# A change to a kernel

A Trainium2 kernel in raw Bass. Each change is traced through the code before it is run; then its result is given, and at the end why.

## The inputs

From the reference program:

~~~python
D_MODEL = 1024
BATCH = 1
SEQ = 512
DEPTH = 2
CHUNK = 64
EPS = 1e-6
HEAD_DIM = 64
ATTN_WIDTH = D_MODEL // 2
ATTN_HEADS = ATTN_WIDTH // HEAD_DIM
ROPE_DIM = HEAD_DIM // 4
ROPE_THETA = 500000.0
IDX_HEADS = 4
IDX_DIM = 64
IDX_SCALE = (IDX_DIM ** -0.5) * (IDX_HEADS ** -0.5)
TOPK_MAX = 256
QBLOCK = 64
CONV_WIDTH = D_MODEL // 2
CONV_GROUPS = 8
CONV_K = 3
N_BRANCH = 2
MLP_HIDDEN = 4 * D_MODEL
PROJ_SIZES = (ATTN_WIDTH, ATTN_WIDTH, ATTN_WIDTH, IDX_HEADS * IDX_DIM, IDX_DIM, IDX_HEADS,
              CONV_WIDTH, CONV_WIDTH, CONV_WIDTH, N_BRANCH * D_MODEL)
IN_COLS = sum(PROJ_SIZES)
DEPTH_2 = 1
ATTN_WIDTH_2 = D_MODEL // 2
ATTN_HEAD_DIM = 64
N_ATTN_HEADS = ATTN_WIDTH_2 // ATTN_HEAD_DIM
MLSTM_WIDTH = D_MODEL - ATTN_WIDTH_2
N_MLSTM_HEADS = 4
MLSTM_HEAD_DIM = MLSTM_WIDTH // N_MLSTM_HEADS
MLSTM_CHUNK = 64
CONV_WIDTH_2 = 4
DILATED_PATTERNS = ((128, 1), (512, 4), (2048, 16))
ATTN_BLOCK = 128
ATTN_SCALE = ATTN_HEAD_DIM ** -0.5
N_MOD = 6
def setup_inputs(seed=0):
    out = dict(first_inputs(seed))
    for name, value in second_inputs(seed + 1).items():
        if name != "x":
            out[name + "_2"] = value
    return out
def setup_inputs(seed=0):
    import zlib
    import numpy as np
    out = dict(_drawn_inputs(seed))
    spreads = {}
    factors = {'g_mix_2': 5.21,
     'b_conv_2': 64.0,
     'b_igate_2': 64.0,
     'q_norm_g_2': 8.0,
     'k_norm_g_2': 8.0,
     'mlstm_norm_g_2': 22.047,
     'g_ffn_2': 11.193}
    for name, (base, spread) in spreads.items():
        noise = np.random.default_rng([zlib.crc32(name.encode()), seed]).standard_normal(out[name].shape)
        drawn = base * np.exp(spread * noise) if base else spread * noise
        out[name] = __import__('jax').numpy.asarray(drawn.astype(out[name].dtype))
    for name, factor in factors.items():
        out[name] = (out[name] * factor).astype(out[name].dtype)
    return out
~~~

## The kernel

This version passes the check below. Parts that the changes do not touch are left out, as marked.

~~~python
import numpy as np
from contextlib import ExitStack
import concourse.bass as bass
from concourse import mybir
F32 = mybir.dt.float32
F32R = mybir.dt.float32r
ALU = mybir.AluOpType
ACT = mybir.ActivationFunctionType
AX_X = mybir.AxisListType.X
P = 128
S = 512
D = 1024
KT = D // P
LAYERS = 2
HEADS, HD = 8, 64
IDX_HEADS = 4
TOPK = min(256, S // 4)
ATT = HEADS * HD
AT = ATT // P
TT = S // P
MH = 4
CHUNKS = 4
D_FF = 2816
FF_TILES = [8, 8, 6]
EPS = 1e-6
NEG = -1.0e30
# ... lines 27 to 29 left out
ROW, FIRST_FREE = 4 * S, 16512
B_IQ, B_IK, B_Q, B_K, B_V, B_CONV, B_G1, B_YCONV, B_G0, B_YATT, B_MIX, B_MLP = 0, 1, 2, 4, 6, 8, 14, 18, 20, 24, 26, 30
LAYER_BLOCKS = B_MLP + 8 * CHUNKS
C_QA, C_KA, C_VA, C_IF, C_QM, C_KM, C_VM, C_OG, C_OUT, C_FF = 0, 2, 4, 6, 7, 9, 11, 13, 15, 19
HEAD2_SLOTS = [t for t in range(2 * C_IF, 2 * C_OUT) if t != 2 * C_IF + 1]
F_ROW = 32
SECOND_BLOCKS = C_FF + sum(n + 4 for n in FF_TILES)
T_OUT = 2 * C_OUT
# ... lines 38 to 45 stand in the diff
TRI = [0, 128, 384, 768, 1280]
TRT = [0, 512, 896, 1152, 1280]
ROPE_SLOT = [0, 1, 2, 4, 5, 6, 7, 8, 9, 10, 11]
ROPE_GROUPS = ((0, 3), (3, 7), (7, 11))
ROPE_TURN = (5, 9, 13)
# ... lines 51 to 68 left out
def nth(layer, per_layer, k, step=1):
    return layer * (per_layer * step) + k * step + step
def two_blocks(nc, weights, ada, c_rows, consts, rope, tri_bias, mult_bias, tri_mask, layer_params, params, x_in, selectors, out):
    with ExitStack() as ctx:
        def sb(name, shape, dt=F32, scope=ctx):
            return scope.enter_context(nc.sbuf_tensor(name, shape, dt))
        sb("front", [P, (ROW - FIRST_FREE % ROW) // 4])
        x = sb("x", [P, KT, S])
        a_hi = sb("a_hi", [P, KT, S], F32R)
        a_lo = sb("a_lo", [P, KT, S], F32R)
# ... lines 79 to 89 stand in the diff
        mt = sb("mt", [P, S])
        one = ExitStack()
        q = sb("q", [P, AT, S], F32, one)
        k = sb("k", [P, AT, S], F32, one)
        iqk = sb("iqk", [P, 3, S], F32, one)
        pr = sb("pr", [P, TRI[TT]], F32, one)
        pt = sb("pt", [P, TRT[TT]], F32, one)
        one.close()
        two = ExitStack()
        b_hi = sb("b_hi", [P, KT, S], F32R, two)
        b_lo = sb("b_lo", [P, KT, S], F32R, two)
# ... lines 101 to 107 stand in the diff
        sp = sb("sp", [P, SP_N])
        mod = sb("mod", [P, 48])
        gs = sb("gs", [P, 2 * KT])
        ada_s = sb("ada_s", [P, 2])
# ... lines 112 to 120 left out
        next_gain = sb("next_gain", [P, KT])
        shift_parts = sb("shift_parts", [P, KT, 2], F32R)
        shift_sum = sb("shift_sum", [P, 2])
        ps = [ctx.enter_context(nc.psum_tensor(f"ps{b}", [P, S], F32)) for b in range(8)]
        def sem(name):
            return ctx.enter_context(nc.semaphore(name))
# ... lines 127 to 134 left out
        w_loaded = [sem(f"w_loaded{s}") for s in range(2)]
        w_hi_ready = sem("w_hi_ready")
        v_halves = sem("v_halves")
        w_lo_ready = sem("w_lo_ready")
        tile_done = sem("tile_done")
        bank_free = [sem(f"bank_free{b}") for b in range(4)]
# ... lines 141 to 182 left out
        h_ready = sem("h_ready")
        h_hi = sem("h_hi")
# ... lines 185 to 202 left out
        gate_scaled = sem("gate_scaled")
# ... lines 204 to 235 left out
        m_turned = sem("m_turned")
        m_out = sem("m_out")
        m_hi = sem("m_hi")
        m_split = sem("m_split")
# ... lines 240 to 245 stand in the diff
            return t[:, slot, :].rearrange("p (k c) -> p k c", k=deep)[:, kt, c0:c0 + n]
        rot_m, ident, ones, half = (kc[:, c:c + P] for c in (K_ROT, K_ID, K_ONES, K_HALF))
        iq, ik = iqk[:, 0:2, :], iqk[:, 2:3, :]
        pr2 = iqk[:, :, :].rearrange("p a b -> p (a b)")[:, 0:TRI[TT]]
        probs, turned_probs = (pr, pr2), (pt, pr)
        acc = yc[:, KT - 1, :]
# ... lines 252 to 254 left out
        c_row, *ada_p = (yc[:, c:c + 2, :].rearrange("p a b -> p (a b)") for c in (0, 2, 4))
        mv_end = TT * MH * (P + 2)
        mv = yc_all[:, 0:mv_end].rearrange("p (t h c) -> p t h c", t=TT, h=MH)
        mq, mk = yc_all[:, mv_end:].rearrange("p (h t) -> p h t", h=MH), g[:, 0:4, :]
        og = [cs_rope[:, 0, :], mt[:, :], iq[:, 0, :], iq[:, 1, :]]
        tri = cs_rope[:, 1, 0:P]
        sel, iw_rows = mrows[:, 0, :], mrows[0:MH, 1, :]
        row_a, row_b, row_e, row_g = g[0:MH, 6, :], g[0:MH, 7, :], mrows[0:MH, 1, :], rms[0:MH, :]
        row_parts, sel_parts = (b_hi[0:F_ROW + MH, e, :] for e in range(2))
# ... lines 264 to 268 left out
        gained_acc, gain_sq = yc[:, KT - 2, :], qcol[:, 2, 0:KT]
        m_bank, m_pr = (ps[3][:, :], ps[2][:, :], ps[7][:, :], ps[7][:, :]), (bias, pr)
        num_bank = [ps[b][:, 0:2 * (P + 2)].rearrange("p (t c) -> p t c", t=2) for b in (3, 2)]
        rope_tiles = [iq[:, 0, :], iq[:, 1, :], ik[:, 0, :], *(q[:, i, :] for i in range(AT)), *(k[:, i, :] for i in range(AT))]
        rope_group = [g[:, 4, :], g[:, 5, :], g[:, 6, :]]
        def rotary(r, e):
# ... lines 275 to 280 stand in the diff
        @block.sync
        def _(sync):
            for e in range(4):
                piece = slice(e * BLK // 4, (e + 1) * BLK // 4)
                sync.dma_start(w_raw[:, 0, piece], weights[0][:, piece]
                               ).then_inc(w0_loaded[e] if e < 3 else w_loaded[0], 16)
                if e == 0:
                    for n in range(2):
                        sync.dma_start(x[:, n, :], x_in[n * P:(n + 1) * P]).then_inc((x_first, x_loaded[0])[n], 16)
                else:
                    sync.dma_start(x[:, 2 * e:2 * e + 2, :], x_in[2 * e * P:2 * (e + 1) * P].rearrange(
                        "(n p) t -> p n t", p=P)).then_inc(x_loaded[e], 16)
# ... lines 293 to 305 stand in the diff
            sync.wait_ge(stored, 16 * KT)
        @block.gpsimd
        def _(pool):
            def low_piece(s, e):
                piece = slice(e * BLK // 4, (e + 1) * BLK // 4)
                nc.gpsimd.tensor_tensor(w_lo[:, s, piece], w_raw[:, s, piece], f32(w_hi[:, s, piece]), ALU.subtract
                                        ).then_inc(w_lo_ready, 1)
            for s in range(2):
                for e in range(4):
                    pool.wait_ge(first_hi, 4 * s + e + 1)
                    low_piece(s, e)
            def split(n, s):
# ... lines 318 to 327 stand in the diff
                waited = set()
                def low(kt, deep=KT):
                    part = kt * 4 // deep
                    if part not in waited:
                        waited.add(part)
                        pe.wait_ge(w_lo_ready, nth(L, 4 * LAYER_BLOCKS, first + part))
                return low
            def product(o, s, deep, depth, c0, m, hi, lo, low, tiles=1, between=None, at=5):
                for kt in range(depth):
                    low(kt, deep)
                    if between is not None and kt == at:
                        between()
                    wh, wl = wcols(w_hi, s, deep, kt, c0, m), wcols(w_lo, s, deep, kt, c0, m)
                    nc.tensor.matmul(o, wh, hi(kt), start=kt == 0, stop=False)
                    nc.tensor.matmul(o, wh, lo(kt), start=False, stop=False)
                    last = nc.tensor.matmul(o, wl, hi(kt), start=False, stop=kt == depth - 1)
                last.then_inc(tile_done, tiles)
            def tile(L, t, s, deep, c0, hi, lo, low, m=P, depth=None, uses=None, tiles=1, between=None, at=5):
                pe.wait_ge(bank_free[t % 4], nth(L, LAYER_TILES // 4, t // 4 if uses is None else uses))
                product(ps[t % 4][0:m, :], s, deep, depth or deep, c0, m,
                        lambda kt: hi[:, kt, :], lambda kt: lo[:, kt, :], low, tiles, between, at)
            def tile_pair(o, s, src, ready, low, depth=KT, deep=None):
                for kt in range(depth):
                    ready(kt)
                    low(kt, deep or depth)
                    for u in range(len(o)):
# ... lines 354 to 357 left out
                        if kt == depth - 1:
                            last.then_inc(tile_done, 1)
            def high_first(o, s, hi_ready, lo_ready, count, low):
                for kt in range(KT):
                    low(kt)
                    pe.wait_ge(hi_ready, count(kt))
# ... lines 364 to 367 left out
                    pe.wait_ge(lo_ready, count(kt))
                    for u in range(2):
                        last = nc.tensor.matmul(o[u], parts[u][0], a_lo[:, kt, :], start=False, stop=kt == KT - 1)
                        if kt == KT - 1:
                            last.then_inc(tile_done, 1)
            def token_tiles(L, t, s, tokens, half, low, uses):
                for tt in tokens:
# ... lines 375 to 385 left out
                    if half == 1:
                        last.then_inc(tile_done, 1)
# ... lines 388 to 658 left out
            def m_maxima(h):
                if h == 0:
                    pe.wait_ge(row_split, 1)
                if h < 2:
                    b = (3, 2)[h]
                    pe.wait_ge(bank_free[b], nth(L, LAYER_TILES // 4, SECOND_BANKS[:T_OUT].count(b)))
# ... lines 665 to 668 left out
            for j in range(C_OUT):
# ... lines 670 to 674 left out
                if j == 1:
                    for u in range(2):
                        pe.wait_ge(bank_free[t + u], nth(L, LAYER_TILES // 4, BANK_USES[t + u]))
# ... lines 678 to 731 left out
            def attended(n):
# ... lines 733 to 735 left out
                pe.wait_ge(bank_free[n % 2], nth(L, LAYER_TILES // 4, BANK_USES[t]))
# ... lines 737 to 757 left out
            for n in range(4):
                pe.wait_ge(bank_free[n], nth(L, LAYER_TILES // 4, BANK_USES[T_OUT + KT + n]))
            tile_pair([ps[n][:, :] for n in range(4)], (C_OUT + 2) % 2, (a_hi, a_lo),
                      lambda kt: pe.wait_ge(m_split, kt + 1), lows[2], depth=AT)
            for n in range(4):
                t = T_OUT + KT + 4 + n
# ... lines 764 to 774 stand in the diff
                        continue
                    if j == C_FF + 1:
                        for u in range(2):
                            pe.wait_ge(bank_free[2 + u], nth(L, LAYER_TILES // 4, BANK_USES[t + u]))
                        tile_pair((ps[2][:, :], ps[3][:, :]), j % 2, (a_hi, a_lo), normed_ready(1), low)
                        j += 1
                        continue
                    for u in range(2):
                        tile(L, SECOND_BANKS[t + u], j % 2, KT, u * P, a_hi, a_lo, low, uses=BANK_USES[t + u])
                    j += 1
                for b in range(4):
                    t = T_FF + 2 * (j - C_FF)
                    low = low_parts(L, 4 * j)
                    if b == 0:
                        for u in range(2):
                            pe.wait_ge(bank_free[SECOND_BANKS[t + u]], nth(L, LAYER_TILES // 4, BANK_USES[t + u]))
                        tile_pair([ps[SECOND_BANKS[t + u]][:, :] for u in range(2)], j % 2, (b_hi, b_lo),
                                  lambda kt: pe.wait_ge(h_split, nth(L, 8 * CHUNKS, hid + kt)), low, depth=nt, deep=KT)
                        j += 1
                        continue
                    for u in range(2):
                        tile(L, SECOND_BANKS[t + u], j % 2, KT, u * P, b_hi, b_lo, low, depth=nt, uses=BANK_USES[t + u])
# ... lines 797 to 799 left out
        def _(act):
            def w_split(L, n, at=0):
                act.wait_ge(w_loaded[n % 2], nth(L, LAYER_BLOCKS // 2, at * 4 + n // 2, 16))
                nc.scalar.activation(w_hi[:, n % 2, :], w_raw[:, n % 2, :], ACT.Copy).then_inc(w_hi_ready, 1)
            def x_parts(n, gain, square_first=False):
                if square_first:
                    nc.scalar.activation(g[:, n % 2, :], x[:, n, :], ACT.Square).then_inc(x_sq, 1)
                nc.scalar.activation(a_hi[:, n, :], x[:, n, :], ACT.Copy, scale=gain).then_inc(x_hi, 1)
# ... lines 808 to 831 left out
            def pair_out(L, pair):
                act.wait_ge(pair_done, nth(L, AT, pair))
                nc.scalar.activation(q[:, pair, :], ps[7][:, :], ACT.Copy).then_inc(pair_copied, 1)
            def y_high(L, i):
                act.wait_ge(pair_copied, nth(L, AT, i))
                nc.scalar.activation(y_hi[:, i, :], q[:, i, :], ACT.Copy).then_inc(y_hi_ready, 1)
            act.dma_start(sp[:, :], params).then_inc(params_loaded, 16)
            def first_piece(s, e):
                piece = slice(e * BLK // 4, (e + 1) * BLK // 4)
                nc.scalar.activation(w_hi[:, s, piece], w_raw[:, s, piece], ACT.Copy).then_inc(first_hi, 1)
# ... lines 842 to 845 left out
            for e in range(4):
                act.wait_ge(w0_loaded[e] if e < 3 else w_loaded[0], 16)
# ... lines 848 to 858 left out
            act.wait_ge(w_loaded[1], 16)
# ... lines 860 to 864 left out
            def beside(L, s, t):
                b = t % 4
                if s < 2:
                    nc.scalar.activation(iq[:, s, :], ps[b][:, :], ACT.Copy).then_inc(bank_free[b], 1)
# ... lines 869 to 887 left out
                if 2 * B_CONV <= s < 2 * B_G1 and (s - 2 * B_CONV) % 6 >= 4:
                    i = 2 * ((s - 2 * B_CONV) // 6) + s % 2
                    act.wait_ge(cy_ready, nth(L, AT, i))
                    nc.scalar.activation(y_hi[:, i, :], g[:, 6 + s % 2, :], ACT.Copy).then_inc(cy_hi, 1)
# ... lines 892 to 910 left out
            with act.Fori(0, LAYERS) as L:
                for j in range(B_MLP):
                    t0, t1 = first_tile(j), first_tile(j + 1)
# ... lines 914 to 987 left out
            def modulated(base, shift):
                for n in range(KT):
# ... lines 990 to 1001 left out
                    nc.scalar.activation(a_hi[:, n, :], g[:, 4 + n % 2, :], ACT.Identity,
                                         bias=mod[:, shift + n:shift + n + 1]).then_inc(xm_hi, 1)
# ... lines 1004 to 1013 left out
            for j in range(C_OUT):
                for u in range(2):
# ... lines 1016 to 1020 left out
                    elif j in (C_VA, C_VM):
                        if u:
                            act.wait_ge(v_halves, nth(L, 1, (C_VA, C_VM).index(j)))
                    else:
                        act.wait_ge(tile_done, nth(L, LAYER_TILES, t))
# ... lines 1026 to 1045 left out
                    if j in (C_VA + 1, C_VM + 1):
                        first = C_VA if j < C_IF else C_VM
                        for tt in (2 * u, 2 * u + 1):
                            n = 2 * first + tt
                            act.wait_ge(tile_done, nth(L, LAYER_TILES, n))
# ... lines 1051 to 1054 left out
                            nc.scalar.activation(dst, src, ACT.Copy).then_inc(bank_free[n % 4], 1)
                        if u:
                            act.drain().then_inc((v2_ready, mv_ready)[first == C_VM], 1)
                    if C_QM <= j < C_VM:
# ... lines 1059 to 1061 left out
                        nc.scalar.activation(g[:, 4 + i % 2, :], ps[b][:, :], ACT.Identity,
                                             scale=sp[:, SP_WCONV + 24 + i:SP_WCONV + 25 + i],
                                             bias=sp[:, SP_BCONV + i:SP_BCONV + i + 1]).then_inc(mc_first, 1)
# ... lines 1065 to 1071 left out
                    if t == 2 * C_VM + 5:
                        act.wait_ge(m_rows, 1)
                        nc.scalar.activation(row_parts[0:MH, :], row_g, ACT.Copy).then_inc(row_hi, 1)
                        nc.scalar.activation(row_e, row_b, ACT.Exp, scale=-1.0).then_inc(m_exp, 1)
                    if t == 2 * C_VM + 1:
# ... lines 1077 to 1084 left out
                        nc.scalar.activation(row_e, row_e, ACT.Ln, bias=1.0).then_inc(f_log, 1)
# ... lines 1086 to 1088 left out
                    if C_OG <= j:
                        i = t - 2 * C_OG
                        nc.scalar.activation(og[i], ps[b][:, :], ACT.Tanh, scale=0.5).then_inc(bank_free[b], 1)
                        if i == MH - 1:
                            act.drain().then_inc(og_ready, 1)
            def m_high(h):
                act.wait_ge(m_out, h + 1)
                nc.scalar.activation(a_hi[:, h, :], g[:, 4 + h, :], ACT.Copy, scale=mgain[:, h:h + 1]).then_inc(m_hi, 1)
# ... lines 1097 to 1110 left out
            nc.scalar.activation(y_hi[:, AT - 1, :], ps[7][:, :], ACT.Copy).then_inc(y_hi_ready, 1)
            for h in range(MH + 2):
                if h < MH:
                    act.wait_ge(m_gap, h + 1)
                    nc.scalar.activation(m_pr[h % 2][:, :], m_pr[h % 2][:, :], ACT.Exp, scale=-1.0).then_inc(m_decay, 1)
                if h >= 2:
                    m_taken(h - 2)
                if h == MH:
                    m_sqrt(0, slice(0, 2))
                    act.wait_ge(tile_done, nth(L, LAYER_TILES, T_OUT + 3))
                    w_split(L, C_OUT + 2)
            m_high(0)
            m_high(1)
            m_sqrt(1, slice(2, MH))
            for h in range(2, MH):
                m_high(h)
                if h == 2:
                    act.wait_ge(tile_done, nth(L, LAYER_TILES, T_OUT + KT - 1))
                    w_split(L, C_OUT + 3)
            nc.scalar.activation(shift_parts[:, :, 0], mod[:, 3 * KT:4 * KT], ACT.Copy).then_inc(shift_hi, 1)
            for n in range(KT):
                act.wait_ge(tile_done, nth(L, LAYER_TILES, T_OUT + KT + n))
                if n == 3:
                    w_split(L, C_FF)
                act.wait_ge(x_ready, nth(L, 2 * KT, n))
                nc.scalar.activation(g[:, n % 2, :], x[:, n, :], ACT.Square).then_inc(x_sq, 1)
                nc.scalar.activation(b_hi[:, n, :], x[:, n, :], ACT.Copy, scale=gs[:, KT + n:KT + n + 1]).then_inc(gate_hi, 1)
# ... lines 1138 to 1168 stand in the diff
                return nc.vector.tensor_tensor(out_, a, b_, op)
            def take(L, t, out_, scale):
                dve.wait_ge(tile_done, nth(L, LAYER_TILES, t))
                tt(out_, ps[t % 4][:, :], scale, ALU.mult).then_inc(bank_free[t % 4], 1)
            def refined(out_, root_, mean, y):
# ... lines 1174 to 1179 left out
                nc.vector.scalar_tensor_tensor(out_, root_, 1.5, y, ALU.add, ALU.mult)
                dve.drain()
            def refine(y, root_, mean, tmp, out_sem=None):
# ... lines 1183 to 1188 left out
                nc.vector.tensor_scalar(tmp, tmp, -0.5, 1.5, ALU.mult, ALU.add)
                dve.drain()
                last = tt(y, y, tmp, ALU.mult)
                if out_sem is not None:
                    last.then_inc(out_sem, 1)
            def norm(L, which, copy=True):
# ... lines 1195 to 1199 left out
                nc.vector.tensor_copy(g[:, 2, :].rearrange("p (t c) -> p t c", t=TT),
                                      rms_col[:, 0:TT].unsqueeze(2).to_broadcast([P, TT, P])).then_inc(rms_spread, 1)
# ... lines 1202 to 1205 left out
            def low(L, n, k_, gain, gained=False):
                if n == KT - 1:
                    squares(L, n, k_, gained)
                dve.wait_ge(x_hi, nth(L, 2 * KT, k_))
                nc.vector.scalar_tensor_tensor(a_lo[:, n, :], x[:, n, :], gain, f32(a_hi[:, n, :]), ALU.mult,
                                               ALU.subtract).then_inc(x_split, 1)
                if n < KT - 1:
                    squares(L, n, k_, gained)
            def squares(L, n, k_, gained=False, end=KT - 1):
                dve.drain()
                dve.wait_ge(x_sq, nth(L, 2 * KT, k_))
# ... lines 1217 to 1228 left out
            nc.vector.memset(f32(b_hi[:, 0, 0:2 * P]), 0.0).then_inc(warm_set, 1)
# ... lines 1230 to 1234 left out
            for n in range(KT):
# ... lines 1236 to 1238 left out
                nc.vector.scalar_tensor_tensor(a_lo[:, n, :], x[:, n, :], gain, f32(a_hi[:, n, :]), ALU.mult,
                                               ALU.subtract).then_inc(x_split, 1)
                for m in {3: (0,), 5: (1,), 6: (2,), 7: (3, 4, 5, 6, 7)}.get(n, ()):
# ... lines 1242 to 1244 left out
                    else:
                        tt(acc, acc, first_sq[m], ALU.add).then_inc(sq_added, 1)
# ... lines 1247 to 1266 left out
            def y_low(L, i):
                dve.wait_ge(y_hi_ready, nth(L, AT, i))
                tt(y_lo[:, i, :], q[:, i, :], f32(y_hi[:, i, :]), ALU.subtract).then_inc(y_split, 1)
            def gated_conv(L, t):
                i = t - first_tile(B_YCONV)
                dve.wait_ge(gate_tanh, nth(L, 2 * KT, i))
                dve.wait_ge(tile_done, nth(L, LAYER_TILES, t))
                nc.vector.scalar_tensor_tensor(yc[:, i, :], g[:, i, :], 1.0, ps[t % 4][:, :], ALU.add, ALU.mult
                                               ).then_inc(bank_free[t % 4], 1)
            def convolve(L, s):
                pair, kind, e = (s - 2 * B_CONV) // 6, (s - 2 * B_CONV) % 6 // 2, s % 2
# ... lines 1278 to 1297 left out
            def beside(L, s, t):
# ... lines 1299 to 1350 left out
                if s in TOPK_SLOT:
# ... lines 1352 to 1358 left out
                    if s == TOPK_SLOT[-1]:
                        left = bias[:, TRI[1]:]
# ... lines 1361 to 1385 left out
            def modulation_gain(e):
                gain, scale = ((SP_GMIX, KT), (SP_GFFN, 4 * KT))[e]
# ... lines 1388 to 1393 left out
            with dve.Fori(0, LAYERS) as L:
                for j in range(B_YATT):
                    t0, t1 = first_tile(j), first_tile(j + 1)
# ... lines 1397 to 1426 left out
                def chunk(c, last_chunk):
# ... lines 1428 to 1446 left out
                    def h_low(n):
                        dve.wait_ge(h_hi, nth(L, 8 * CHUNKS, c * 8 + n))
                        tt(b_lo[:, n, :], g[:, 6 + n % 2, :], f32(b_hi[:, n, :]), ALU.subtract).then_inc(h_split, 1)
                        dve.drain()
# ... lines 1451 to 1620 left out
            tt(y_lo[:, AT - 1, :], ps[7][:, :], f32(y_hi[:, AT - 1, :]), ALU.subtract).then_inc(y_split, 1)
# ... lines 1622 to 1628 left out
            def m_means(heads):
# ... lines 1630 to 1639 left out
                nc.vector.scalar_tensor_tensor(ms, ms, 1.0 / P, den, ALU.mult, ALU.add).then_inc(m_ms, 1)
# ... lines 1641 to 1644 left out
            def m_scaled(h):
                tt(k[:, h, :].rearrange("p (t c) -> p t c", t=TT), g[:, 4 + h, :].rearrange("p (t c) -> p t c", t=TT),
                   mcol[:, 3, h, :].unsqueeze(2).to_broadcast([P, TT, P]), ALU.mult).then_inc(m_spread, 1)
# ... lines 1648 to 1651 left out
            def m_low(h):
                dve.wait_ge(m_hi, h + 1)
                nc.vector.scalar_tensor_tensor(a_lo[:, h, :], g[:, 4 + h, :], mgain[:, h:h + 1], f32(a_hi[:, h, :]),
                                               ALU.mult, ALU.subtract).then_inc(m_split, 1)
            def attended(n):
                dve.wait_ge(tile_done, nth(L, LAYER_TILES, T_OUT + n))
                nc.vector.scalar_tensor_tensor(x[:, n, :], ps[n % 2][:, :], mod[:, 2 * KT + n:2 * KT + n + 1],
                                               x[:, n, :], ALU.mult, ALU.add).then_inc(bank_free[n % 2], 1)
# ... lines 1660 to 1699 left out
            def gate_low(n):
                dve.wait_ge(gate_hi, n + 1)
                nc.vector.scalar_tensor_tensor(b_lo[:, n, :], x[:, n, :], gs[:, KT + n:KT + n + 1], f32(b_hi[:, n, :]),
                                               ALU.mult, ALU.subtract).then_inc(gate_split, 1)
            shift_low(1)
            for n in range(KT):
                t = T_OUT + KT + n
                dve.wait_ge(tile_done, nth(L, LAYER_TILES, t))
                nc.vector.scalar_tensor_tensor(x[:, n, :], ps[n % 4][:, :], mod[:, 2 * KT + n:2 * KT + n + 1],
                                               x[:, n, :], ALU.mult, ALU.add).then_inc(bank_free[n % 4], 1)
# ... lines 1710 to 1715 left out
            norm(L, 1, copy=False)
            modulated(KT, 1, 3 * KT)
            shift_taken(1)
            for u in range(2):
# ... lines 1720 to 1756 stand in the diff
    ang = np.arange(S, dtype=np.float32)[:, None] * inv[None, :]
    c = np.zeros((P, 2, S), np.float32)
    for f in range(P):
        c[f, 0, :] = np.cos(ang[:, f % half])
# ... lines 1761 to 1774 left out
def key_biases():
    t = np.arange(P)
    near = np.where(t[None, :] < (t[:, None] // 64 + 1) * 64, 0.0, NEG).astype(np.float32)
# ... lines 1778 to 1783 left out
def kernel(**inputs):
# ... lines 1785 to 1801 left out
        for pair in range(2):
# ... lines 1803 to 1816 left out
    for nt in FF_TILES:
# ... lines 1818 to 1821 left out
    weights = np.concatenate(parts)
# ... lines 1823 to 1840 left out
    near, many = key_biases()
# ... lines 1842 to 1861 left out
    args = [nc.dram_tensor(n, v.shape, mybir.dt.from_np(v.dtype), kind="ExternalInput").ap() for n, v in arrays.items()]
    args.append(nc.dram_tensor("out", (D, S), F32, kind="ExternalOutput").ap())
# ... lines 1864 to 1866 left out
~~~

## The check

Each version is built for the chip and then run in the instruction-level simulator with its race detector on. The run must end, and the outputs must be finite and agree with the reference within bounds. A version can fail by a data race, a semaphore race, a deadlock, NaN or inf, wrong values, a read of memory that it has not written, or a refusal by the build. The simulator fills memory that was never written with NaN and refuses most reads of bytes that still belong to an earlier tile.

## Change 1, to the kernel above

~~~diff
--- before.py
+++ after.py
@@ -38,8 +38,32 @@
 T_FF = T_OUT + 2 * KT
 SECOND_BANKS = [t % 4 for t in range(T_OUT)] + [n % 2 for n in range(KT)] + [n % 4 for n in range(KT)]
 SECOND_BANKS += [(t - T_FF) % 4 for t in range(T_FF, T_FF + 2 * (SECOND_BLOCKS - C_FF))]
-BANK_USES = [SECOND_BANKS[:t].count(b) for t, b in enumerate(SECOND_BANKS)]
 BLOCKS = LAYERS * LAYER_BLOCKS + SECOND_BLOCKS
+def feed_forward():
+    plan, j, hid = [], C_FF, 0
+    for nt in FF_TILES:
+        for b in range(nt + 4):
+            kind = "down" if b >= nt else "up" if b % 2 else "gate"
+            plan.append((j + b, kind, hid, b, nt))
+        j, hid = j + nt + 4, hid + nt
+    return plan
+FAST = [j for j, kind, *_ in feed_forward() if kind != "down" and j >= C_FF + 5]
+FIRST_FAST = LAYERS * LAYER_BLOCKS + FAST[0]
+HK, HS = KT // 2, S // 2
+def bank_uses():
+    count, tiles, fast = [0] * 4, [], {}
+    for t, b in enumerate(SECOND_BANKS):
+        j = C_FF + (t - T_FF) // 2
+        if t >= T_FF and j in FAST:
+            tiles.append(None)
+            if (t - T_FF) % 2 == 0:
+                fast[j] = list(count)
+                count = [n + 1 for n in count]
+        else:
+            tiles.append(count[b])
+            count[b] += 1
+    return tiles, fast
+BANK_USES, FAST_USES = bank_uses()
 def first_tile(j):
     return 2 * j + 2 * min(max(j - B_YCONV, 0), 2) + 2 * min(max(j - B_YATT, 0), 2)
 LAYER_TILES = first_tile(LAYER_BLOCKS)
@@ -79,11 +103,24 @@
         w_raw = sb("w_raw", [P, 2, BLK])
         w_hi = sb("w_hi", [P, 2, BLK], F32R)
         w_lo = sb("w_lo", [P, 2, BLK], F32R)
-        v = sb("v", [P, TT, ATT])
-        y_hi = sb("y_hi", [P, AT, S], F32R)
-        y_lo = sb("y_lo", [P, AT, S], F32R)
-        g = sb("g", [P, KT, S])
-        cs_rope = sb("cs_rope", [P, 2, S])
+        three = ExitStack()
+        v = sb("v", [P, TT, ATT], F32, three)
+        y_hi = sb("y_hi", [P, AT, S], F32R, three)
+        y_lo = sb("y_lo", [P, AT, S], F32R, three)
+        g = sb("g", [P, KT, S], F32, three)
+        three.close()
+        x_parts_4 = ExitStack()
+        xs = [sb(f"xs{i}", [P, 2, HK, HS], F32R, x_parts_4) for i in range(4)]
+        x_parts_4.close()
+        xs_raw = sb("xs_raw", [P, 4, 2, HK * HS])
+        sb("g_end", [P, HK, S])
+        six = ExitStack()
+        cs_rope = sb("cs_rope", [P, 2, S], F32, six)
+        six.close()
+        seven = ExitStack()
+        ws4 = sb("ws4", [P, 2, HK * P], F32R, seven)
+        seven.close()
+        sb("region_4", [P, 2, S])
         mrows = sb("mrows", [F_ROW + MH, 2, S])
         kc = sb("kc", [P, K_N])
         rms = sb("rms", [P, S])
@@ -101,7 +138,15 @@
         two.close()
         one.enter_context(nc.sbuf_tensor("region_1", [P, 2 * KT * S], F32))
         ctx.enter_context(one)
-        yc_all = sb("yc", [P, KT * S + 2 * TT * MH])
+        four = ExitStack()
+        yc_all = sb("yc", [P, KT * S + 2 * TT * MH], F32, four)
+        four.close()
+        five = ExitStack()
+        ws = sb("ws", [P, 2, 2, HK * P], F32R, five)
+        sums = sb("sums", [P, 7, HS], F32, five)
+        p1_copy = sb("p1_copy", [P, HS], F32, five)
+        five.close()
+        sb("region_3", [P, KT * S + 2 * TT * MH])
         bias = sb("bias", [P, TRI[TT]])
         rms_col = sb("rms_col", [P, 3 * TT])
         lp = sb("lp", [P, LP_N])
@@ -240,6 +285,19 @@
         silu_done = sem("silu_done")
         x_final = sem("x_final")
         stored = sem("stored")
+        t_raw = sem("t_raw")
+        t_hi = sem("t_hi")
+        t_split = sem("t_split")
+        raw_copied = sem("raw_copied")
+        s_sum = sem("s_sum")
+        p1_used = sem("p1_used")
+        s_hi = sem("s_hi")
+        s_split = sem("s_split")
+        s1_split = sem("s1_split")
+        late_hi = sem("late_hi")
+        part_done = sem("part_done")
+        p1_copied = sem("p1_copied")
+        results_made = sem("results_made")
         block = ctx.enter_context(nc.Block())
         yc = yc_all[:, 0:KT * S].rearrange("p (k t) -> p k t", k=KT)
         def wcols(t, slot, deep, kt, c0, n):
@@ -275,6 +333,17 @@
             group = [r < end for _, end in ROPE_GROUPS].index(True)
             at = ROTARY * (2 * (r - ROPE_GROUPS[group][0]) + e)
             return rope_tiles[r][HD * e:HD * e + ROTARY, :], rope_group[group][at:at + ROTARY, :]
+        def quad(w, slot, u, kh):
+            return w[:, slot, :].rearrange("p (k c) -> p k c", k=KT)[:, HK * kh:HK * (kh + 1), u * P:(u + 1) * P]
+        def in_bank(b):
+            return ps[b][:, :].rearrange("p (k c) -> p k c", k=HK)
+        def sum_parts(i):
+            t = ws4 if i == 2 else ws[:, i, :, :]
+            return [t[:, e, :].rearrange("p (k c) -> p k c", k=HK) for e in range(2)]
+        x_sums = [[t[:, e, :, :] for e in range(2)] for t in xs]
+        x_sums_f32 = [xs_raw[:, i, 1, :].rearrange("p (n t) -> p n t", n=HK) for i in range(4)]
+        s1_raw = bias[:, 0:HK * P].rearrange("p (k c) -> p k c", k=HK)
+        result = [sums[:, 2 * u:2 * u + 2, :].rearrange("p a b -> p (a b)") for u in range(2)]
         first_sq = [ps[b][:, :] for b in (3, 4, 5, 7)] * 2
         def f32(ap):
             return ap.bitcast(F32)
@@ -293,13 +362,17 @@
             sync.dma_start(w_raw[:, 1, :], weights[1]).then_inc(w_loaded[1], 16)
             for dst, src in ((kc[:, :], consts), (cs_rope[:, :, :], rope), (bias[:, 0:P], tri_bias)):
                 sync.dma_start(dst, src).then_inc(setup_loaded, 16)
-            with sync.Fori(1, BLOCKS // 2) as pair:
+            with sync.Fori(1, FIRST_FAST // 2) as pair:
                 for s in range(2):
                     sync.wait_ge(w_lo_ready, pair * 8 + 4 * (s - 1))
                     sync.dma_start(w_raw[:, s, :], weights[bass.ds(pair * 2 + s, 1)].rearrange("a p n -> p (a n)")
                                    ).then_inc(w_loaded[s], 16)
-            sync.wait_ge(w_lo_ready, 4 * (BLOCKS - 2))
-            sync.dma_start(w_raw[:, 0, :], weights[BLOCKS - 1]).then_inc(w_loaded[0], 16)
+            for n in range(FIRST_FAST // 2 * 2, BLOCKS):
+                sync.wait_ge(w_lo_ready, 4 * (n - 1))
+                before = n - 2 - LAYERS * LAYER_BLOCKS
+                if before in FAST:
+                    sync.wait_ge(s_sum, 4 * FAST.index(before) + 4)
+                sync.dma_start(w_raw[:, n % 2, :], weights[n]).then_inc(w_loaded[n % 2], 16)
             for n in range(KT):
                 sync.wait_ge(x_final, n + 1)
                 sync.dma_start(out[n * P:(n + 1) * P, :], x[:, n, :]).then_inc(stored, 16)
@@ -318,10 +391,29 @@
                 pool.wait_ge(w_hi_ready, n - 1)
                 for e in range(4):
                     low_piece(s, e)
-            with pool.Fori(1, BLOCKS // 2) as pair:
+            def low_quad(s, u, kh):
+                nc.gpsimd.tensor_tensor(quad(w_lo, s, u, kh), quad(w_raw, s, u, kh), f32(quad(w_hi, s, u, kh)), ALU.subtract
+                                        ).then_inc(w_lo_ready, 1)
+            def split_fast(n, k_):
+                s = n % 2
+                pool.wait_ge(w_hi_ready, n - 1)
+                low_quad(s, 0, 0)
+                low_quad(s, 0, 1)
+                pool.wait_ge(s_hi, 3 * k_ + 1)
+                hi, lo = sum_parts(0)
+                nc.gpsimd.tensor_tensor(lo, s1_raw, f32(hi), ALU.subtract).then_inc(s1_split, 1)
+                pool.wait_ge(late_hi, k_ + 1)
+                low_quad(s, 1, 0)
+                low_quad(s, 1, 1)
+            with pool.Fori(1, FIRST_FAST // 2) as pair:
                 for s in range(2):
                     split(pair * 2 + s, s)
-            split(BLOCKS - 1, (BLOCKS - 1) % 2)
+            for n in range(FIRST_FAST // 2 * 2, BLOCKS):
+                j = n - LAYERS * LAYER_BLOCKS
+                if j in FAST:
+                    split_fast(n, FAST.index(j))
+                else:
+                    split(n, n % 2)
         @block.tensor
         def _(pe):
             def low_parts(L, first):
@@ -764,11 +856,58 @@
                 pe.wait_ge(bank_free[n], nth(L, LAYER_TILES // 4, BANK_USES[t]))
                 product(ps[n][:, :], (C_OUT + 3) % 2, AT, AT, n * P, P, lambda kt: a_hi[:, kt, :], lambda kt: a_lo[:, kt, :],
                         lows[3])
+            def fast_block(j):
+                k_, s, t = FAST.index(j), j % 2, T_FF + 2 * (j - C_FF)
+                b11, b21, b22 = ([m[:, HK * kh:HK * (kh + 1), HS * th:HS * (th + 1)] for m in (a_hi, a_lo)]
+                                 for kh, th in ((0, 0), (1, 0), (1, 1)))
+                def raw(u, kh):
+                    return [quad(w, s, u, kh) for w in (w_hi, w_lo)]
+                def part(o, form, moving):
+                    (fh, fl), (mh, ml) = form, moving
+                    for kt in range(HK):
+                        nc.tensor.matmul(o, fh[:, kt, :], mh[:, kt, :], start=kt == 0, stop=False)
+                        nc.tensor.matmul(o, fh[:, kt, :], ml[:, kt, :], start=False, stop=False)
+                        last = nc.tensor.matmul(o, fl[:, kt, :], mh[:, kt, :], start=False, stop=kt == HK - 1)
+                    return last
+                def low_ready(i):
+                    pe.wait_ge(w_lo_ready, nth(L, 4 * LAYER_BLOCKS, 4 * j + i))
+                def free(b):
+                    pe.wait_ge(bank_free[b], nth(L, LAYER_TILES // 4, FAST_USES[j][b]))
+                def moving_ready(i):
+                    if k_ == 0:
+                        pe.wait_ge(t_split, i + 1)
+                left, right = slice(0, HS), slice(HS, S)
+                free(3)
+                low_ready(0)
+                part(ps[3][:, left], raw(0, 0), b11).then_inc(part_done, 1)
+                free(0)
+                low_ready(1)
+                part(ps[0][:, left], raw(0, 1), b21).then_inc(part_done, 1)
+                pe.wait_ge(s_split, 2 * k_ + 1)
+                moving_ready(1)
+                part(ps[0][:, right], sum_parts(1), x_sums[1]).then_inc(part_done, 1)
+                free(1)
+                pe.wait_ge(s1_split, k_ + 1)
+                moving_ready(0)
+                part(ps[1][:, left], sum_parts(0), x_sums[0]).then_inc(part_done, 1)
+                low_ready(2)
+                moving_ready(2)
+                part(ps[1][:, right], raw(1, 0), x_sums[2]).then_inc(part_done, 1)
+                free(2)
+                pe.wait_ge(s_split, 2 * k_ + 2)
+                part(ps[2][:, left], sum_parts(2), b22).then_inc(part_done, 1)
+                low_ready(3)
+                moving_ready(3)
+                part(ps[2][:, right], raw(1, 1), x_sums[3]).then_inc(tile_done, 2)
             j, hid = C_FF, 0
             for nt in FF_TILES:
                 for b in range(nt):
                     t = T_FF + 2 * (j - C_FF)
                     low = low_parts(L, 4 * j)
+                    if j in FAST:
+                        fast_block(j)
+                        j += 1
+                        continue
                     if j == C_FF:
                         plain_gates(j % 2, low)
                         j += 1
@@ -1138,31 +1277,77 @@
             w_split(L, C_FF + 1)
             root(L, 1)
             modulated(KT, 3 * KT)
-            j, hid = C_FF, 0
-            for nt in FF_TILES:
-                for b in range(nt + 4):
-                    t = T_FF + 2 * (j - C_FF)
-                    for u in range(2):
-                        act.wait_ge(tile_done, nth(L, LAYER_TILES, t + u))
-                        if u and C_FF < j < SECOND_BLOCKS - 2:
-                            w_split(L, j + 2)
-                        if j == C_FF:
-                            act.wait_ge(gate_scaled, u + 1)
-                            nc.scalar.activation(g[:, u, :], g[:, u, :], ACT.Silu, bias=shift_sum[:, u:u + 1]
+            def raw_copies(f):
+                k_ = FAST.index(f)
+                act.wait_ge(w_loaded[f % 2], nth(L, LAYER_BLOCKS // 2, f // 2, 16))
+                if k_ > 0:
+                    act.wait_ge(s_sum, 4 * k_ - 1)
+                nc.scalar.activation(in_bank(4), quad(w_raw, f % 2, 1, 0), ACT.Copy)
+                nc.scalar.activation(in_bank(5), quad(w_raw, f % 2, 0, 0), ACT.Copy).then_inc(raw_copied, 1)
+            def column_high(f, u):
+                raw, hi = (m[:, f % 2, :].rearrange("p (k c) -> p k c", k=KT)[:, :, u * P:(u + 1) * P] for m in (w_raw, w_hi))
+                return nc.scalar.activation(hi, raw, ACT.Copy)
+            def p1_copy_out(j):
+                k_ = FAST.index(j)
+                act.wait_ge(part_done, 6 * k_ + 1)
+                if k_ > 0:
+                    act.wait_ge(p1_used, k_)
+                nc.scalar.activation(p1_copy[:, :], ps[3][:, 0:HS], ACT.Copy).then_inc(p1_copied, 1)
+                act.drain().then_inc(bank_free[3], 1)
+            def sum_high(f, i):
+                k_ = FAST.index(f)
+                act.wait_ge(s_sum, 4 * k_ + (2, 4, 4)[i])
+                if k_ > 0:
+                    act.wait_ge(part_done, 6 * (k_ - 1) + (4, 3, 6)[i])
+                nc.scalar.activation(sum_parts(i)[0], (s1_raw, in_bank(6), in_bank(7))[i], ACT.Copy).then_inc(s_hi, 1)
+            def next_weights(j):
+                f = j + 1
+                if f not in FAST:
+                    w_split(L, f)
+                    if j in FAST:
+                        p1_copy_out(j)
+                    return
+                column_high(f, 0).then_inc(w_hi_ready, 1)
+                if j in FAST:
+                    p1_copy_out(j)
+                act.wait_ge(s_sum, 4 * FAST.index(f) + 2)
+                column_high(f, 1).then_inc(late_hi, 1)
+                for i in (1, 0, 2):
+                    sum_high(f, i)
+            for j, kind, hid, b, nt in feed_forward():
+                t = T_FF + 2 * (j - C_FF)
+                if j == FAST[0] - 1:
+                    act.wait_ge(h_ready, nth(L, 8 * CHUNKS, 1))
+                    for i in range(4):
+                        act.wait_ge(t_raw, i + 1)
+                        nc.scalar.activation(x_sums[i][0], x_sums_f32[i], ACT.Copy, scale=(1.0, -1.0)[i % 2]).then_inc(t_hi, 1)
+                if C_FF + 2 <= j < SECOND_BLOCKS - 1:
+                    next_weights(j)
+                elif j in FAST:
+                    p1_copy_out(j)
+                for u in range(2):
+                    act.wait_ge(tile_done, nth(L, LAYER_TILES, t + u))
+                    if u and j + 2 in FAST:
+                        raw_copies(j + 2)
+                    if j == C_FF:
+                        act.wait_ge(gate_scaled, u + 1)
+                        nc.scalar.activation(g[:, u, :], g[:, u, :], ACT.Silu, bias=shift_sum[:, u:u + 1]
+                                             ).then_inc(silu_done, 1)
+                    elif kind == "gate":
+                        n = hid + b + u
+                        if n >= 2:
+                            act.wait_ge(h_ready, nth(L, 8 * CHUNKS, n - 2))
+                        if j in FAST:
+                            act.wait_ge(results_made, FAST.index(j) + 1)
+                            nc.scalar.activation(g[:, 4 + u, :], result[u], ACT.Silu, scale=(1.0, -1.0)[u]
                                                  ).then_inc(silu_done, 1)
-                        elif b < nt and b % 2 == 0:
-                            n = hid + b + u
-                            if n >= 2:
-                                act.wait_ge(h_ready, nth(L, 8 * CHUNKS, n - 2))
-                            nc.scalar.activation(g[:, 4 + u, :], ps[SECOND_BANKS[t + u]][:, :], ACT.Silu
-                                                 ).then_inc(silu_done, 1)
-                            act.drain().then_inc(bank_free[SECOND_BANKS[t + u]], 1)
-                        elif b < nt:
-                            n = hid + b - 1 + u
-                            act.wait_ge(h_ready, nth(L, 8 * CHUNKS, n))
-                            nc.scalar.activation(b_hi[:, n - hid, :], g[:, 6 + u, :], ACT.Copy).then_inc(h_hi, 1)
-                    j += 1
-                hid += nt
+                            continue
+                        nc.scalar.activation(g[:, 4 + u, :], ps[SECOND_BANKS[t + u]][:, :], ACT.Silu).then_inc(silu_done, 1)
+                        act.drain().then_inc(bank_free[SECOND_BANKS[t + u]], 1)
+                    elif kind == "up":
+                        n = hid + b - 1 + u
+                        act.wait_ge(h_ready, nth(L, 8 * CHUNKS, n))
+                        nc.scalar.activation(b_hi[:, n - hid, :], g[:, 6 + u, :], ACT.Copy).then_inc(h_hi, 1)
         @block.vector
         def _(dve):
             def tt(out_, a, b_, op):
@@ -1720,37 +1905,116 @@
                 dve.wait_ge(tile_done, nth(L, LAYER_TILES, T_FF + u))
                 tt(g[:, u, :], ps[u][:, :], rms[:, :], ALU.mult).then_inc(bank_free[u], 1)
                 dve.drain().then_inc(gate_scaled, 1)
-            j, hid = C_FF, 0
-            for nt in FF_TILES:
+            def x_sums_raw():
+                shift = 3 * KT
+                apart = next_gain[:, 0:HK]
+                tt(apart, mod[:, shift + HK:shift + KT], mod[:, shift:shift + HK], ALU.subtract)
+                for n in range(HK):
+                    t1, t2, t3, t4 = (m[:, n, :] for m in x_sums_f32)
+                    near, far = cs_rope[:, 0, :], cs_rope[:, 1, :]
+                    far_shift = mod[:, shift + HK + n:shift + HK + n + 1]
+                    for o, m in ((near, n), (far, HK + n)):
+                        nc.vector.scalar_tensor_tensor(o, x[:, m, :], gs[:, KT + m:KT + m + 1], ps[6][:, :], ALU.mult, ALU.mult)
+                    dve.drain()
+                    last = [tt(t1, near[:, 0:HS], near[:, HS:S], ALU.subtract)]
+                    dve.drain()
+                    last.append(nc.vector.scalar_tensor_tensor(t2, far[:, HS:S], far_shift, t1, ALU.add, ALU.add))
+                    last.append(nc.vector.scalar_tensor_tensor(t3, far[:, HS:S], apart[:, n:n + 1], near[:, HS:S],
+                                                               ALU.add, ALU.subtract))
+                    dve.drain()
+                    last.append(nc.vector.scalar_tensor_tensor(t4, far[:, 0:HS], far_shift, t2, ALU.add, ALU.subtract))
+                    if n == HK - 1:
+                        for done in last:
+                            done.then_inc(t_raw, 1)
+                    dve.drain()
+            def x_sums_low():
+                for i, (hi, lo) in enumerate(x_sums):
+                    dve.wait_ge(t_hi, i + 1)
+                    nc.vector.scalar_tensor_tensor(lo, x_sums_f32[i], (1.0, -1.0)[i % 2], f32(hi), ALU.mult, ALU.subtract
+                                                   ).then_inc(t_split, 1)
+            def weight_sums(f):
+                k_ = FAST.index(f)
+                a11, a12, a21, a22 = (quad(w_raw, f % 2, u, kh) for u in range(2) for kh in range(2))
+                dve.wait_ge(raw_copied, k_ + 1)
+                if k_ > 0:
+                    dve.wait_ge(s1_split, k_)
+                tt(s1_raw, in_bank(4), a22, ALU.add).then_inc(s_sum, 1)
+                tt(a21, in_bank(4), a11, ALU.add).then_inc(s_sum, 1)
+                dve.drain()
+                tt(in_bank(6), in_bank(5), s1_raw, ALU.add).then_inc(s_sum, 1)
+                dve.drain()
+                tt(in_bank(7), in_bank(6), a12, ALU.add).then_inc(s_sum, 1)
+            def sum_low(f, i):
+                dve.wait_ge(s_hi, 3 * FAST.index(f) + (2, 1, 3)[i])
+                hi, lo = sum_parts(i)
+                tt(lo, in_bank((5, 6, 7)[i]), f32(hi), ALU.subtract).then_inc(s_split, 1)
+            def two(ap):
+                return ap.rearrange("p (a b) -> p a b", a=2)
+            def first_sums(j, hidden):
+                k_ = FAST.index(j)
+                dve.wait_ge(p1_copied, k_ + 1)
+                dve.wait_ge(part_done, 6 * k_ + 3)
+                if hidden is not None:
+                    dve.wait_ge(silu_done, hidden)
+                tt(sums[:, 0:5:4, :], two(ps[0][:, :]), p1_copy[:, :].unsqueeze(1).to_broadcast([P, 2, HS]), ALU.add
+                   ).then_inc(bank_free[0], 1)
+                dve.drain().then_inc(p1_used, 1)
+            def middle_sums(j):
+                dve.wait_ge(part_done, 6 * FAST.index(j) + 5)
+                tt(sums[:, 5:7, :], two(ps[1][:, :]), sums[:, 4:5, :].to_broadcast([P, 2, HS]), ALU.add)
+                dve.drain()
+                tt(sums[:, 3, :], ps[1][:, 0:HS], sums[:, 6, :], ALU.add).then_inc(bank_free[1], 1)
+            def last_sums(j):
+                dve.wait_ge(tile_done, nth(L, LAYER_TILES, T_FF + 2 * (j - C_FF) + 1))
+                tt(sums[:, 1:3, :], two(ps[2][:, :]), sums[:, 5:7, :], ALU.add).then_inc(bank_free[2], 1)
+                dve.drain().then_inc(results_made, 1)
+            for j, kind, hid, b, nt in feed_forward():
+                t = T_FF + 2 * (j - C_FF)
                 def h_low(n):
                     dve.wait_ge(h_hi, nth(L, 8 * CHUNKS, n))
                     tt(b_lo[:, n - hid, :], g[:, 6 + n % 2, :], f32(b_hi[:, n - hid, :]), ALU.subtract
                        ).then_inc(h_split, 1)
-                for b in range(nt):
-                    if b % 2:
-                        for u in range(2):
-                            t, n = T_FF + 2 * (j - C_FF) + u, hid + b - 1 + u
-                            dve.wait_ge(tile_done, nth(L, LAYER_TILES, t))
-                            dve.wait_ge(silu_done, n + 1)
-                            b_ = SECOND_BANKS[t]
-                            tt(g[:, 6 + u, :], ps[b_][:, :], g[:, u if n < 2 else 4 + u, :], ALU.mult
-                               ).then_inc(bank_free[b_], 1)
-                            dve.drain().then_inc(h_ready, 1)
-                        for u in range(2):
-                            h_low(hid + b - 1 + u)
-                        dve.drain()
-                    j += 1
-                for n in range(KT):
-                    t = T_FF + 2 * (j - C_FF) + n
-                    dve.wait_ge(tile_done, nth(L, LAYER_TILES, t))
-                    last = nc.vector.scalar_tensor_tensor(x[:, n, :], ps[SECOND_BANKS[t]][:, :],
-                                                          mod[:, 5 * KT + n:5 * KT + n + 1], x[:, n, :],
-                                                          ALU.mult, ALU.add)
-                    last.then_inc(bank_free[SECOND_BANKS[t]], 1)
-                    if nt == FF_TILES[-1]:
-                        dve.drain().then_inc(x_final, 1)
-                j += 4
-                hid += nt
+                if j == FAST[0] - 3:
+                    x_sums_raw()
+                if j == FAST[0] - 1:
+                    x_sums_low()
+                if j + 1 in FAST:
+                    weight_sums(j + 1)
+                if j in FAST:
+                    first_sums(j, hid + b if kind == "up" else None)
+                if j + 1 in FAST:
+                    sum_low(j + 1, 1)
+                if j in FAST:
+                    middle_sums(j)
+                if j + 1 in FAST:
+                    sum_low(j + 1, 2)
+                if j in FAST:
+                    last_sums(j)
+                if kind == "up":
+                    for u in range(2):
+                        n = hid + b - 1 + u
+                        dve.wait_ge(silu_done, n + 1)
+                        silu = g[:, u if n < 2 else 4 + u, :]
+                        if j in FAST:
+                            nc.vector.scalar_tensor_tensor(g[:, 6 + u, :], result[u], (1.0, -1.0)[u], silu, ALU.mult, ALU.mult)
+                        else:
+                            dve.wait_ge(tile_done, nth(L, LAYER_TILES, t + u))
+                            b_ = SECOND_BANKS[t + u]
+                            tt(g[:, 6 + u, :], ps[b_][:, :], silu, ALU.mult).then_inc(bank_free[b_], 1)
+                        dve.drain().then_inc(h_ready, 1)
+                    for u in range(2):
+                        h_low(hid + b - 1 + u)
+                    dve.drain()
+                if kind == "down":
+                    for u in range(2):
+                        n = 2 * (b - nt) + u
+                        dve.wait_ge(tile_done, nth(L, LAYER_TILES, t + u))
+                        last = nc.vector.scalar_tensor_tensor(x[:, n, :], ps[SECOND_BANKS[t + u]][:, :],
+                                                              mod[:, 5 * KT + n:5 * KT + n + 1], x[:, n, :],
+                                                              ALU.mult, ALU.add)
+                        last.then_inc(bank_free[SECOND_BANKS[t + u]], 1)
+                        if nt == FF_TILES[-1]:
+                            dve.drain().then_inc(x_final, 1)
 def rope_constants():
     half = HD // 8
     inv = (1.0 / (np.float32(500000.0) ** (np.arange(0, 2 * half, 2, dtype=np.float32) / np.float32(2 * half)))).astype(np.float32)
~~~

### Trace

**Step 1. The hunks, in order.**
- Constants: `feed_forward`, `FAST`, `FIRST_FAST`, `bank_uses`. Bank counts for `bank_free[0..3]` are recomputed.
- SBUF: `xs`, `xs_raw` over `v`/`y_hi`/`y_lo`/`g`; `ws4` over `cs_rope`; `ws`, `sums`, `p1_copy` over `yc`.
- Thirteen semaphores, among them `s_sum`, `s_hi`, `s_split`, `s1_split`, `late_hi`, `part_done`.
- Views: `quad`, `in_bank` (ps4 to ps7), `sum_parts`, `x_sums`, `s1_raw` in `bias`, `result`.
- Sync: the loop stops at `FIRST_FAST`, then an unrolled tail waits on `s_sum`.
- Pool: `low_quad`, `split_fast`.
- PE: `fast_block`, seven half-bank products.
- ACT: `raw_copies`, `column_high`, `sum_high`, `p1_copy_out`, `next_weights`, rewritten loop.
- DVE: `x_sums_raw`, `x_sums_low`, `weight_sums`, `sum_low`, the result sums, rewritten loop.

**Step 2. Indices.** C_FF = 19. Gate/up blocks are 19..26, 31..38 and 43..48; down blocks are 27..30, 39..42 and 49..52. `FAST` is 24, 25, 26, 31..38, 43..48, 17 blocks. LAYER_BLOCKS = 62, so FIRST_FAST = 148 and BLOCKS = 177. The sync loop runs pairs 1..73, blocks 2..147, and its tail runs 148..176. For n = 148 it waits for `w_lo_ready` 588 = 4·147, so blocks 0..146 are split. Slot 0's previous owner is 146, so the count fits. For n = 150, `before` = 24 and the wait is `s_sum` 4. The last, n = 176, has `before` = 50, not fast. Parities agree because 124 is even.

**Step 3. Layout sizes.** `v`+`y_hi`+`y_lo`+`g` = 8+8+8+16 = 40 KiB. `xs_raw` 32 KiB + `g_end` 8 KiB = 40 KiB. `xs` is 4·8 = 32 KiB. `ws4` is 4 KiB, equal to `cs_rope`. `ws` 8 + `sums` 7 + `p1_copy` 1 = 16 KiB, inside `region_3`. There is no growth. `xs_raw[:, 3]` lies on `g[:, 0:4]`; `g[:, 4:8]` stays free for silu and products. DVE writes its half, on `g[:, 2:4]`, at j = 21; ACT writes the half on `g[:, 0:2]` at j = 23, after its wait for `h_ready`, so after block 20's own reads of `g[:, 0]` and `g[:, 1]`.

**Step 4. Is the seven-product scheme right?** The stationary sums are s1 = a21+a22, a21' = a21+a11, bank 6 = a11+s1 and bank 7 = bank 6+a12. With row 1 negated these are the Winograd sums. The moving sums should be B11−B12, −(B22+B11−B12), B22−B12 and T4. `t1` is B11−B12, `t2` is B22+t1 with scale −1, `t3` uses `apart` (far shift minus near shift), and `t4` is B21−t2 with scale −1. All four match. Row 1 comes out negated, and both `(1.0, -1.0)[u]` factors undo that. The rows collect as C11 in `sums[0]`, C12 in `sums[1]`, −C21 in `sums[2]` and −C22 in `sums[3]`. The formula holds; whether `ps[6]` still holds the spread rms rests on left-out lines.

**Step 5. Are operands legal?** `tt(in_bank(4), a22)` has one PSUM input, as do `in_bank(5), s1_raw`, `in_bank(6), a12`, and all of `first_sums`, `middle_sums` and `last_sums`. The Trainium skill's PSUM page allows VectorE one PSUM tensor input, and fp32 writes are allowed. Pool's new operands (`w_raw`, `w_hi`, `w_lo`, `ws`, `bias`) are all SBUF. A bank holds 512 fp32 and `in_bank` fills exactly that.

**Step 6. Banks 4 to 7 between ACT and DVE.** `raw_copies(25)` waits for `s_sum` 3, the third sum of block 24, which is the last reader of banks 4 and 5. `sum_high(f, 1)` reads bank 6 after `s_sum` 4k+4, so DVE's fourth sum has finished reading it. `sum_low(f, 1)` waits for `s_hi` 3k+1. These are ordered if ACT's increments mean what the waits assume, which the next step counts.

**Step 7. What does each value of `s_hi` mean?** ACT issues `for i in (1, 0, 2): sum_high(f, i)`, each ending in `.then_inc(s_hi, 1)`. For k = 0, i = 1 gives 1, i = 0 gives 2, i = 2 gives 3. DVE's table `(2, 1, 3)[i]` agrees: part 0 needs 3k+2. Pool's `split_fast` has:
`pool.wait_ge(s_hi, 3 * k_ + 1)`
`hi, lo = sum_parts(0)`
`nc.gpsimd.tensor_tensor(lo, s1_raw, f32(hi), ALU.subtract)`.
Pool therefore waits for 1 and reads `ws[:, 0, 0]`, written by the instruction whose increment makes 2. Value 1 only says that `ws[:, 1, 0]` is written.

**Step 8. Does another wait close it?** Before this instruction Pool waits only for `w_hi_ready` n−1. ACT increments that in `column_high(f, 0)`, ahead of all three `sum_high` calls. `late_hi` is waited for afterwards, and is also incremented before the sums. The two `low_quad` calls before the read take time but establish no order with ACT. Nothing orders Pool's read against ACT's write of `ws[:, 0, 0]`. At k = 0 the read may find old `yc` bytes.

**Step 9. Middle and last trips.** At k = 1 Pool waits for 4 and needs 5; at k = 16 it waits for 49 and needs 50. Pool's write of `lo` is exposed too. ACT's i = 1 has waited for `part_done` 6(k−1)+3, but PE's reads of `sum_parts(0)` end at 6(k−1)+4, the wait belonging to i = 0. That is a second unordered pair, from the same count.

**Step 10. Would a deadlock come earlier?** At j = 23, DVE's `weight_sums(24)` needs `raw_copied` 1, given by ACT at j = 22. ACT then has `s_sum` 4 and issues the sums. Pool gives `s1_split` 1, and PE needs that plus `t_split`, supplied by `x_sums_low` at j = 23. At j = 24 DVE waits for `raw_copied` 2, given by ACT at the end of j = 23. `p1_copy_out(24)` needs `part_done` 1, whose waits are all earlier. `bank_free` gains one per bank per fast block: bank 3 from ACT, 0 to 2 from DVE, as `FAST_USES` assumes. No cycle appears.

**Step 11. Weighing.** The algebra, the space and the progress of waits hold on the printed lines. The fault is Pool's `s_hi` threshold, one short for the part it reads, unordered on every schedule from the first fast block onward. Wrong values would only be a consequence. With the race detector on, the forecast is a data race on `ws[:, 0, 0]` between ACT and Pool.

Verdict before the run: it fails with a data race (chance of passing: 4 in 100).

### Result

The version failed with a data race.

~~~text
RaceCondition: Single-core race (core 0)
READ(ws) without proper synchronization with prior op WRITE(ws) which is Activation instruction #864, but this READ is only synchronized with Activation instructions through #863.
Prior Instruction I-10162 : ACT Activation wait:S[s_sum]>=2 out=[dt.float32r@ws_set:[[2048, 128], [1, 512]]] in=[dt.float32@bias_set:[[1280, 128], [1, 512]], 0, 1, 0] func=ActivationFunctionType.Copy  update:S[s_hi]++1
Current Instruction I-227 :  PL TensorTensor wait:S[s_hi]>=1 out=[dt.float32r@ws_set+512:[[2048, 128], [1, 512]]] in=[dt.float32@bias_set:[[1280, 128], [1, 512]], dt.float32@ws_set:[[2048, 128], [1, 512]]] op=AluOpType.subtract  update:S[s1_split]++1
~~~

## Trying a fix

Step 7 found it: the message's current instruction is Pool's subtract, waiting `s_hi` >= 1, while its prior one, ACT #864, writes `ws` for part 0 with the increment to 2. A repair must supply 3k+2; `sum_low` already uses (2, 1, 3), so only Pool's line changes.

~~~diff
--- before.py
+++ after.py
@@ -400,5 +400,5 @@
                 low_quad(s, 0, 0)
                 low_quad(s, 0, 1)
-                pool.wait_ge(s_hi, 3 * k_ + 1)
+                pool.wait_ge(s_hi, 3 * k_ + 2)
                 hi, lo = sum_parts(0)
                 nc.gpsimd.tensor_tensor(lo, s1_raw, f32(hi), ALU.subtract).then_inc(s1_split, 1)
~~~

Count 3k+2 covers ACT's write of part 0, and that write has itself waited for `part_done` 6(k-1)+4, so Pool's write of the low part also follows PE's last reads. The later wait adds no cycle: ACT's part 0 needs only the previous block's fourth product, whose `s1_split` Pool gave earlier. The remaining risk is a second fault behind this early stop, such as region reuse or `ps[6]` in left-out lines. Chance of passing: 85 in 100.

The patched version passed the check.

The run confirms that with `3 * k_ + 2` the check passes, race detector included; the patched version was not run on a chip. It cures the fault: Pool gives up only a start before the copy it reads. The forecast's "needs only the previous block's fourth product" is too narrow: `sum_high` also waits for `s_sum`, and part 0 follows part 1's `s_sum` 4k+4. The try's "must supply 3k+2" holds for ACT's order (1, 0, 2): issuing (0, 1, 2) on ACT, with DVE's table (1, 2, 3) and Pool's `3 * k_ + 1` kept, would by the same counts also mend it; that version was not run.

## Why change 1 failed

The rule that decides the case is that a wait on a counter that one engine's compute instructions raise covers what its count completes, in the order of issue, not the part with the same index. It comes from the code's own counts and from the Trainium skill's architecture overview, by which engines run in parallel and synchronize only through semaphores. Before the change, the only ACT output that Pool's `split` read was `w_hi`, which `w_hi_ready` counts with one increment per whole block. A chip would be exposed too: Pool could subtract stale bytes and give PE a wrong low part (not run on a chip).

The trace in hindsight. The forecast was right. Step 7 decided it, and step 8 ruled out the other waits as cover; both hold. Rechecked: 17 fast blocks, with the counts of step 9 at the middle and last trips. Step 9's second hazard, Pool's write of `lo` against PE's earlier reads, was not reported by the run. It is there only where the previous fast block is the block just before: for blocks 31 and 43 (k = 3 and 11), ACT has already waited for `tile_done` of a down block that PE issues after those reads. The patched version does not have it, since Pool's new count follows ACT's own wait for those reads. Step 4 left the rms contents of `ps[6]` to left-out lines; the patched version's agreement with the reference settles that doubt for the simulator, as its completed run does for step 10's progress argument.

To carry over. When one semaphore, raised by one engine's compute instructions, counts several parts, list in the order of issue which part each count completes and compare every consumer's threshold with the part it reads, on each engine separately.
